# A change to a kernel

A Trainium2 kernel in raw Bass. Each change is traced through the code before it is run; then its result is given, and at the end why.

## The inputs

From the reference program:

~~~python
D_MODEL = 1024
BATCH = 1
SEQ = 512
DEPTH = 1
DEC_BATCH = 8
DEC_SEQ = 1
PAST_LEN = 4096
PAGE_SIZE = 128
MIX = D_MODEL
RET_WIDTH = MIX // 2
RET_HEADS = 4
RET_DK = RET_WIDTH // RET_HEADS
RET_DV = RET_WIDTH // RET_HEADS
RET_CHUNK = 128
CONV_WIDTH = MIX - RET_WIDTH
CONV_K = 3
IN_COLS = 4 * RET_WIDTH + 3 * CONV_WIDTH
ROPE_BASE = 10000.0
PEER_HEADS = 8
PEER_NKEYS = 128
PEER_NEXPERTS = PEER_NKEYS * PEER_NKEYS
PEER_DKEY = 256
PEER_HALF = PEER_DKEY // 2
PEER_TOPK = 16
PEER_BLOCK = 128
N_MOD = 6
EPS = 1e-6
kernel_name = "hybrid_retention_shortconv_peer_step"
_drawn_inputs = setup_inputs
def setup_inputs(seed: int = 0) -> dict:
    key = jax.random.key(seed)
    ks = jax.random.split(key, 24)
    f32 = jnp.float32
    nrm = lambda k, shape, s: jax.random.normal(k, shape, f32) * s
    D = D_MODEL
    return {
        "x_prompt": nrm(ks[0], (BATCH, SEQ, D), 1.0),
        "x_sample": nrm(ks[1], (DEC_BATCH, DEC_SEQ, D), 1.0),
        "c_prompt": nrm(ks[2], (BATCH, D), 1.0),
        "c_sample": nrm(ks[3], (DEC_BATCH, D), 1.0),
        "state_ret": nrm(ks[4], (DEPTH, DEC_BATCH, RET_HEADS, RET_DK, RET_DV), 0.5),
        "cache_conv": nrm(ks[5], (DEPTH, DEC_BATCH, CONV_K - 1, CONV_WIDTH), 1.0),
        "w_ada": nrm(ks[6], (DEPTH, D, N_MOD * D), 0.5 * D ** -0.5),
        "b_ada": nrm(ks[7], (DEPTH, N_MOD * D), 0.01),
        "g_pre1": 1.0 + nrm(ks[8], (DEPTH, D), 0.05),
        "g_post1": 1.0 + nrm(ks[9], (DEPTH, D), 0.05),
        "g_pre2": 1.0 + nrm(ks[10], (DEPTH, D), 0.05),
        "g_post2": 1.0 + nrm(ks[11], (DEPTH, D), 0.05),
        "w_in": nrm(ks[12], (DEPTH, D, IN_COLS), D ** -0.5),
        "w_out": nrm(ks[13], (DEPTH, MIX, D), MIX ** -0.5),
        "conv_w": nrm(ks[14], (DEPTH, CONV_K, CONV_WIDTH), CONV_K ** -0.5),
        "conv_b": nrm(ks[15], (DEPTH, CONV_WIDTH), 0.01),
        "w_q": nrm(ks[16], (DEPTH, D, PEER_HEADS * PEER_DKEY), D ** -0.5),
        "sub_keys": nrm(ks[17], (DEPTH, PEER_HEADS, 2, PEER_NKEYS, PEER_HALF), PEER_HALF ** -0.5),
        "u_tab": nrm(ks[18], (DEPTH, PEER_NEXPERTS, D), D ** -0.5),
        "v_tab": nrm(ks[19], (DEPTH, PEER_NEXPERTS, D), PEER_HEADS ** -0.5),
    }
def setup_inputs(seed=0):
    import zlib
    import numpy as np
    out = dict(_drawn_inputs(seed))
    spreads = {}
    factors = {'g_post2': 3.875, 'conv_b': 3.468}
    for name, (base, spread) in spreads.items():
        noise = np.random.default_rng([zlib.crc32(name.encode()), seed]).standard_normal(out[name].shape)
        drawn = base * np.exp(spread * noise) if base else spread * noise
        out[name] = __import__('jax').numpy.asarray(drawn.astype(out[name].dtype))
    for name, factor in factors.items():
        out[name] = (out[name] * factor).astype(out[name].dtype)
    return out
~~~

## The kernel

This version passes the check below. Parts that the changes do not touch are left out, as marked.

~~~python
from contextlib import ExitStack
import numpy as np
import concourse.bass as bass
from concourse import mybir
F32 = mybir.dt.float32
F32R = mybir.dt.float32r
U32 = mybir.dt.uint32
ALU = mybir.AluOpType
ACT = mybir.ActivationFunctionType
AX = mybir.AxisListType
P = 128
D = 1024
KD = D // P
SEQ = 512
NS = 8
T = SEQ + NS
TH = T // 2
RH = 4
CHUNKS = SEQ // P
CK = 3
PAST = 4096
EPS = 1e-6
WC = 256
WB = WC // P
NSLOT = 3
PH = 8
NK = 128
TOPK = 16
HK = PH * TOPK
TT = 112
TILES = -(-T // TT)
ND = (TILES - 1) * TT
TG = T - ND
CH = TT // 4
NCH = ND // CH
GB = 4
NGRP = NK // GB
AHEAD = NK
SCATTERED = 2
CLEARS = 16
LOWEST = -3.0e38
ADA, WIN, WOUT, WQ = "ada", "in", "out", "q"
ADA_AT = [part * KD // WB for part in (0, 2, 5, 6)]
def weight_loads():
    order = [(ADA, n) for n in range(ADA_AT[1])]
    for group in (0, 1, 2, 3, 5, 6, 4):
        order += [(WIN, group * 2 + n) for n in range(2)]
    order += [(ADA, n) for n in range(ADA_AT[1], ADA_AT[2])]
    order += [(WOUT, n) for n in range(D // WC)]
    order += [(ADA, n) for n in range(ADA_AT[2], ADA_AT[3])]
    order += [(WQ, n) for n in range(2 * PH * P // WC)]
    return order
def build(nc, xT, cT, w_ada, b_ada, gains, w_in, w_out, w_q, keysT, utab, vtab, s0, conv_s, conv_w,
# ... lines 54 to 56 left out
    with outer:
        def sb(stack, name, shape, dt=F32, side="left"):
            return stack.enter_context(nc.sbuf_tensor(name, shape, dt, side=side))
        def sem(name):
            return outer.enter_context(nc.semaphore(name))
# ... lines 62 to 66 left out
        co = sb(outer, "co", [P, 4, KD, 1 + NS])
        tsm = sb(outer, "tsm", [P, KD, NS])
        rs = sb(outer, "rs", [P, T])
        ones, ident, iota = cst[:, 0, :], cst[:, 1, :], cst[:, 2, :]
        ps = outer.enter_context(nc.psum_tensor("ps", [P, 8, 512], F32))
        def pair(n):
            return ps[:, 2 * n:2 * n + 2, 0:TH]
        def halves(ap):
            return ap.rearrange("p (a b) -> p a b", a=2)
        def residual(note, await_step, m, slot, x_ok):
            rs_of_samples = rs[:, SEQ:T].unsqueeze(1).to_broadcast([P, KD, NS])
            await_step(note(nc.vector.tensor_tensor(tsm[:], m[:, :, SEQ:T], rs_of_samples, ALU.mult)))
            await_step(note(nc.vector.tensor_tensor(tsm[:], tsm[:], co[:, slot, :, 1:1 + NS], ALU.mult)))
            nc.vector.tensor_tensor(x[:, :, SEQ:T], x[:, :, SEQ:T], tsm[:], ALU.add)
            scaled = []
            for k in range(KD + 1):
                if k < KD:
                    scaled.append(note(nc.vector.tensor_tensor(m[:, k, 0:SEQ], m[:, k, 0:SEQ], rs[:, 0:SEQ],
                                                               ALU.mult)))
                if k:
                    await_step(scaled[k - 1])
                    nc.vector.scalar_tensor_tensor(
                        x[:, k - 1, 0:SEQ], m[:, k - 1, 0:SEQ], co[:, slot, k - 1, 0:1], x[:, k - 1, 0:SEQ],
                        ALU.mult, ALU.add).then_inc(x_ok, 1)
# ... lines 91 to 94 left out
        io = dict(xT=xT, cT=cT, b_ada=b_ada, gains=gains, keysT=keysT, utab=utab, vtab=vtab, s0=s0,
                  conv_s=conv_s, conv_w=conv_w, trig=trig, decay=decay, kdecay=kdecay, consts=consts,
                  starts=starts, yT=yT, ret_p=ret_p, conv_p=conv_p, ret_s=ret_s, conv_so=conv_so,
                  gates=gates_dram, cleared=sem("cleared"))
# ... lines 99 to 103 left out
def mixer_stage(nc, sem, sb, pair, halves, residual, on_chip, hh, hl, qp, io, w_dram):
    x, h, mod, cst, gain, co, tsm, rs, ps = on_chip
    ones, ident = cst[:, 0, :], cst[:, 1, :]
    stack = ExitStack()
    with stack:
# ... lines 109 to 194 left out
        RING = 3
        SUMS = 3
        def read_of(m):
            for start, s in ((Q2, qp_ok), (M0, m_ok), (B0, conv_ok), (X0, u_ok), (C0, cg_ok), (G0, g_ok),
                             (Q0, rot_mul)):
                if m >= start:
                    return s, m - start + 1
        ROWS_1, ROWS_2, ROWS_3 = ADA_AT[1:]
        SPLIT_ROWS = ROWS_1 + 2 * RH
# ... lines 204 to 219 left out
        N_IN, V_AT = 14, 4
        IN_AT = ROWS_1
        HEADS_AT = IN_AT + N_IN
        OUT_AT = HEADS_AT + 2 * RH
        Q_AT = OUT_AT + D // WC
        MIXED = 1 + KD
        SECOND = MIXED + RH
        ADA_BANKS = (((0, 1), 2, 0), ((7,), 7, WC), ((0,), 2, 0))
        def ada_part(n):
            return 0 if n < ROWS_1 else 1 if n < ROWS_2 else 2
        with nc.Block() as block:
            @block.sync
            def _(sp):
                sp.dma_start(cs[:], io["cT"]).then_inc(in_c, 16)
                def load(n):
                    kind, at = order[n]
                    if n >= NSLOT:
                        last = n - NSLOT
                        if last in split:
                            sp.wait_ge(wl_ok, split.index(last) + 1)
                        else:
                            sp.wait_ge(mod_mm, rows_at[last] + 1)
                    sp.dma_start(wr[:, n % NSLOT], w_dram[kind][at]).then_inc(w_slot[n % NSLOT], 16)
                load(0)
                sp.dma_start(x[:], io["xT"]).then_inc(in_x, 16)
                sp.dma_start(cst[:], io["consts"]).then_inc(in_cst, 16)
                for n in range(1, NSLOT):
                    load(n)
                for dst, name in ((bad[:], "b_ada"), (gain[:], "gains"), (cw[:], "conv_w"),
                                  (exs[:, :, 0:CK - 1, :], "conv_s"), (kde[:], "kdecay")):
                    sp.dma_start(dst, io[name]).then_inc(in_misc, 16)
                for n in range(NSLOT, len(order)):
                    load(n)
                    c = n - OUT_AT
                    if c == 0:
                        sp.wait_ge(blank_ok, 1)
                    if 0 <= c < CLEARS:
                        size = NGRP * 2 * SCATTERED // CLEARS
                        i, g = divmod(c * size, NGRP)
                        wide = TT // CH // 2
                        sp.dma_start(io["gates"][g:g + size, :, i * wide:(i + 1) * wide]
                                     .rearrange("g p c a t -> p g (c a t)"),
                                     blank[:].unsqueeze(1).to_broadcast([P, size, TT * GB // 2])).then_inc(io["cleared"], 16)
                    if n == ROWS_1 + 2:
                        sp.dma_start(tg[:], io["trig"]).then_inc(in_trig, 16)
                    if n == ROWS_1 + 6:
                        for hd in range(2):
                            sp.dma_start(dec[:, hd, :], io["decay"][hd]).then_inc(in_dec[hd], 16)
                        sp.dma_start(state, io["s0"]).then_inc(in_state, 16)
                    if n == ROWS_1 + 14:
                        sp.wait_ge(rot_mul, 2 * RH)
                        sp.dma_start(sel, io["starts"]).then_inc(in_sel, 16)
# ... lines 272 to 277 left out
                def weights():
                    n = done[0]
                    done[0] += 1
                    pe.wait_ge(w_slot[n % NSLOT], 16 * (n // NSLOT + 1))
                    return n % NSLOT
                def parts():
                    done[0] += 1
                    i = halved[0]
                    halved[0] += 1
                    pe.wait_ge(wl_ok, i + 1)
                    return i % 2
# ... lines 289 to 320 left out
                def ada_step(first=False):
                    if not first:
                        ada_turn()
                    ada_product()
                def norm_sums(k, ready, count):
                    pe.wait_ge(ready, count)
                    for a in range(2):
                        last = nc.tensor.matmul(pair(SUMS)[:, a, :], ones, mix[:, k, a * TH:(a + 1) * TH],
                                                start=(k == 0), stop=(k == KD - 1))
                    if k == KD - 1:
                        last.then_inc(ss_mm, 1)
# ... lines 332 to 352 left out
                def all_read():
                    for m in range(max(0, made[0] - RING), made[0]):
                        pe.wait_ge(*read_of(m))
# ... lines 356 to 448 left out
                def behind(b):
                    if b:
                        norm_sums(b - 1, m_ok, b)
# ... lines 452 to 469 left out
                def copy_rows(count):
                    for _ in range(count):
                        n = row[0]
                        row[0] += 1
                        banks = ADA_BANKS[ada_part(n)][0]
                        act.wait_ge(mod_mm, n + 1)
                        some = slice(0, (2 if n < SPLIT_ROWS else 1) * (1 + NS))
                        nc.scalar.activation(rows[some, n % 2, :], ps[some, banks[n % len(banks)], 0:WC], ACT.Copy)\
                            .then_inc(row_ok, 1)
                def high(i):
                    n = split[i]
                    act.wait_ge(w_slot[n % NSLOT], 16 * (n // NSLOT + 1))
                    if i >= 2:
                        act.wait_ge(*used[i - 2])
                    nc.scalar.activation(wh[:, i % 2], wr[:, n % NSLOT], ACT.Copy).then_inc(wh_ok, 1)
                def root(n):
                    act.wait_ge(ms_ok, n)
                    nc.scalar.activation(rs[:], rs[:], ACT.Sqrt).then_inc(rt_ok, 1)
                def high_h(n, shift):
                    base = (n - 1) * (1 + KD)
                    act.wait_ge(hk_ok, base + 1)
                    nc.scalar.activation(hh[:, :, SEQ:T], tsm[:], ACT.Copy).then_inc(hh_ok, 1)
                    for k in range(KD):
                        act.wait_ge(hk_ok, base + k + 2)
                        nc.scalar.activation(hh[:, k, 0:SEQ], h[:, k, 0:SEQ], ACT.Identity,
                                             bias=mod[:, shift * KD + k, 0:1]).then_inc(hh_ok, 1)
# ... lines 496 to 555 left out
                def high_rows(hd):
                    act.wait_ge(ret_ok, hd + 1)
                    nc.scalar.activation(hh[:, hd], mix[:, hd], ACT.Copy).then_inc(hh_ok, 1)
# ... lines 559 to 596 left out
            @block.gpsimd
            def _(pool):
                nc.gpsimd.memset(ext[:, :, 0:CK - 1], 0.0).then_inc(zero_ok, 1)
                nc.gpsimd.memset(blank[:], 0.0).then_inc(blank_ok, 1)
                for n in range(2 * RH):
                    pool.wait_ge(rot_mul, n + 1)
                    nc.gpsimd.tensor_tensor(qk[:, n // RH, n % RH, :], mix[:, n % 2, :], mix[:, 2 + n % 2, :],
                                            ALU.add).then_inc(rot_ok, 1)
                pool.wait_ge(in_state, 16)
                for hd in range(RH):
                    nc.gpsimd.tensor_scalar(state[:, :, hd, :], state[:, :, hd, :], 1.0 - 2.0 ** (-5 - hd),
                                            None, ALU.mult).then_inc(s0_ok, 1)
                pool.wait_ge(u_ok, RH)
                pool.wait_ge(in_misc, 16 * 5)
                pool.dma_start(io["conv_p"], ext[:, :, SEQ:SEQ + CK - 1]).then_inc(stored, 16)
                pool.dma_start(io["conv_so"], exs[:, :, 1:CK, :]).then_inc(stored, 16)
                pool.wait_ge(hc_ok, 1)
                nc.gpsimd.tensor_tensor(hl[:, RH:KD], mix[:, RH:KD], hh[:, RH:KD].bitcast(F32), ALU.subtract)\
                    .then_inc(hd_ok, 1)
                for hd in range(2, RH):
                    pool.wait_ge(pr_ok, CHUNKS * (hd - 1))
                    pool.dma_start(dec[:, hd % 2, :], io["decay"][hd]).then_inc(in_dec[hd], 16)
                pool.wait_ge(st_ok, RH)
                pool.dma_start(io["ret_p"], so[:]).then_inc(stored, 16)
                pool.wait_ge(sn_ok, NS)
                pool.dma_start(io["ret_s"], state).then_inc(stored, 16)
                pool.wait_ge(stored, 16 * 4)
            @block.vector
            def _(dve):
                done = [0]
                def note(ins):
                    done[0] += 1
                    ins.then_inc(steps, 1)
                    return done[0]
                def await_step(n):
                    dve.wait_ge(steps, n)
                def link(ins):
                    await_step(note(ins))
                def low(i):
                    dve.wait_ge(wh_ok, i + 1)
                    nc.vector.tensor_tensor(wl[:, i % 2], wr[:, split[i] % NSLOT], wh[:, i % 2].bitcast(F32),
                                            ALU.subtract).then_inc(wl_ok, 1)
                def coefficients(slot, part, g):
                    m = mod[:, part * KD:(part + 1) * KD, :]
                    gb = gain[:, g, :].unsqueeze(2).to_broadcast([P, KD, 1 + NS])
                    if part % 3 == 1:
                        link(nc.vector.scalar_tensor_tensor(co[:, slot], m, 1.0, gb, ALU.add, ALU.mult))
                    else:
                        link(nc.vector.tensor_tensor(co[:, slot], m, gb, ALU.mult))
                def mod_part(part):
                    lo, hi = ADA_AT[part] * WB, ADA_AT[part + 1] * WB
                    bank, col = ADA_BANKS[part][1:]
                    dve.wait_ge(turn_mm, part + 1)
                    sums = ps[:, bank, col:col + (hi - lo) * (1 + NS)].rearrange("p (b s) -> p b s", s=1 + NS)
                    nc.vector.tensor_tensor(mod[:, lo:hi, :], sums,
                                            bad[:, lo:hi].unsqueeze(2).to_broadcast([P, hi - lo, 1 + NS]), ALU.add)\
                        .then_inc(mod_ok, 1)
                    dve.wait_ge(mod_ok, part + 1)
                def inverse_rms(n):
                    dve.wait_ge(ss_mm, n)
                    nc.vector.tensor_scalar(halves(rs[:]), pair(SUMS), 1.0 / D, EPS, ALU.mult, ALU.add)\
                        .then_inc(ms_ok, 1)
                    dve.wait_ge(rt_ok, n)
                    link(nc.vector.reciprocal(rs[:], rs[:]))
                def modulated(n, slot, shift, first_high):
# ... lines 662 to 666 left out
                    for k in range(KD + 2):
                        if k < KD:
                            nc.vector.scalar_tensor_tensor(h[:, k, 0:SEQ], x[:, k, 0:SEQ], co[:, slot, k, 0:1],
                                                           rs[:, 0:SEQ], ALU.mult, ALU.mult).then_inc(hk_ok, 1)
                        if k == 1:
                            dve.wait_ge(hh_ok, first_high + 1)
# ... lines 673 to 683 left out
                nc.vector.tensor_tensor(both[:], ident[0:2 * (1 + NS), 0:1 + NS],
                                        ident[0:2 * (1 + NS), 1 + NS:2 * (1 + NS)], ALU.add).then_inc(both_ok, 1)
                for i in range(ROWS_1 - 1):
                    low(i)
# ... lines 688 to 696 left out
                for i in range(N_IN):
# ... lines 698 to 725 left out
                    if i >= V_AT + 8:
# ... lines 727 to 738 left out
                        for b in range(WB * (i - V_AT - 8), WB * (i - V_AT - 7)):
                            y = halves(mix[:, RH + b, :])
                            dve.wait_ge(proj_mm, B0 + b + 1)
                            nc.vector.tensor_tensor(y, pair((B0 + b) % RING), y, ALU.mult).then_inc(conv_ok, 1)
                low(HEADS_AT)
                for hd in range(RH):
# ... lines 745 to 761 left out
                def low_rows(hd):
                    dve.wait_ge(hh_ok, MIXED + hd + 1)
                    nc.vector.tensor_tensor(hl[:, hd], mix[:, hd], hh[:, hd].bitcast(F32), ALU.subtract)\
                        .then_inc(hl_ok, 1)
# ... lines 766 to 786 left out
                inverse_rms(2)
                residual(note, await_step, scr, 1, x1_ok)
                low(Q_AT)
                inverse_rms(3)
# ... lines 791 to 795 left out
def peer_stage(nc, sem, sb, pair, halves, residual, on_chip, hh, hl, packed, qp, io):
    x, h, mod, cst, gain, co, tsm, rs, ps = on_chip
    ones, ident, iota = cst[:, 0, :], cst[:, 1, :], cst[:, 2, :]
    starts, widths = cst[0:TT, 3, 0:TOPK], cst[0:TT, 3, TOPK:TOPK + 8]
    ROW = [TOPK // (r + 1) for r in range(TOPK)]
    AT = [sum(ROW[:r]) for r in range(TOPK)]
    NC = sum(ROW)
    NW, NH, NA, NV, NL, NG, NE = 3, 3, 2, 3, 3, 8, 2
    LEAD = 2
    NP, FIRST_PAIR = 4, 2
    PARTS = GB
    FIRST_LOW = 3
    A_TILE = 16
    EVERY = 9
    LAST = 2 * NK
    GCH = 16
    G0 = 8
    OH = 4
    SPREAD = TILES - 1 - SCATTERED
    BATCHES = SPREAD * TT // OH
    B0 = 67
    def score_block(i):
        return A_TILE * i
    def exp_block(i):
        return A_TILE * i + 13
    def batches(m):
        return min(BATCHES, max(0, (m - B0) * 5 // 4))
    def batches_of(m):
        return range(batches(m - 1), batches(m))
    def store_at(c):
        last = -(-(c + 1) * CH // OH)
        return next(m for m in range(NK) if batches(m) >= last) + 6
    def summed(n):
        return 0 if n < G0 else min(HK, -(-(n - G0 + 1) * HK // (NK - G0 - 1)))
    stack, early = ExitStack(), ExitStack()
    with stack:
# ... lines 832 to 842 left out
        on_q = qp[:].rearrange("p j t -> p (j t)")
# ... lines 844 to 846 left out
        def raw(m):
            j, at = divmod(m - NK, 2)
            return us[:, m % NW] if j < FIRST_PAIR else pairs[:, j % NP, at]
        def landed(m):
            j = (m - NK) // 2
            if j < FIRST_PAIR:
                return w_in[m % NW], 16 * (m // NW + 1)
            return v_in[j % NP], 16 * PARTS * ((j - FIRST_PAIR) // NP + 1)
# ... lines 855 to 871 left out
        quarter = start[:].bitcast(U32)
        pt = sb(early, "pt", [P, SPREAD, 3, TT])
        ga, eq = (on_q[:, n * NE * OH * P:(n + 1) * NE * OH * P].rearrange("p (e t n) -> p e t n", e=NE, t=OH)
                  for n in range(2))
        stage = sb(early, "stage", [P, 2, NK, CH])
        early.close()
        aa = sb(stack, "aa", [P, NV, GB, ND])
        gt = sb(stack, "gt", [P, NV, NCH, GB, CH])
        ch = sb(stack, "ch", [P, NL, ND], F32R)
        cl = sb(stack, "cl", [P, NL, ND], F32R)
        fg = sb(stack, "fg", [TG, D])
        ag = sb(stack, "ag", [TG, HK])
        acc = h
        squares = qp[:, 0:KD, :]
        in_keys = sem("in_keys")
        w_in = [sem(f"w_in{n}") for n in range(NW)]
        v_in = [sem(f"v_in{n}") for n in range(NP)]
        uh_ok = sem("uh_ok")
        ul_ok = sem("ul_ok")
        w_mm = sem("w_mm")
        a_ok = sem("a_ok")
        a_kept = [sem(f"a_kept{n}") for n in range(NA)]
        s_mm = sem("s_mm")
        s_ok = sem("s_ok")
        steps = sem("peer_dve")
        settled = sem("settled")
        best_ok = sem("best_ok")
# ... lines 899 to 903 left out
        eq_ok = sem("eq_ok")
        g_mm = sem("gate_mm")
        g_ok = sem("gate_ok")
        kept = [sem(f"kept{c}") for c in range(2)]
        aa_in = [sem(f"aa_in{n}") for n in range(NV)]
        g_in = [sem(f"g_in{n}") for n in range(NV)]
        c_ok = sem("c_ok")
        ch_ok = sem("ch_ok")
        cl_ok = sem("cl_ok")
        ag_in = [sem(f"ag_in{n}") for n in range(HK // GCH)]
        vg_in = [sem(f"vg_in{n}") for n in range(NG)]
        fg_ok = sem("fg_ok")
        f_mm = sem("f_mm")
        f_ok = sem("f_ok")
        fsq_ok = sem("fsq_ok")
        ft_mm = sem("ft_mm")
        fss_mm, fms_ok, frt_ok = (sem(n) for n in ("fss_mm", "fms_ok", "frt_ok"))
        y_ok = sem("y_ok")
        y_out = sem("y_out")
        def stored(n):
            return a_kept[n % NA], 32 * (n // NA + 1)
        products = io["ahead"].rearrange("n p t -> (n p t)")
        rows_of_a = products.rearrange("(g p t) -> g p t", p=P, t=GB * T)
        with nc.Block() as block:
            @block.sync
            def _(sp):
                def load(m):
                    if m >= NW:
                        sp.wait_ge(ul_ok, m - NW + 1)
                    src = io["utab"][m].rearrange("p k e -> p (k e)") if m < NK else io["vtab"][:, m - NK, :]
                    sp.dma_start(us[:, m % NW], src).then_inc(w_in[m % NW], 16)
                def load_pair(j):
                    if j < FIRST_PAIR + NP:
                        sp.wait_ge(w_mm, NK)
                    else:
                        sp.wait_ge(ul_ok, NK + 2 * (j - NP + 1))
                    for part in range(PARTS):
                        n, at = divmod(part, PARTS // 2)
                        columns = slice(at * 2 * D // PARTS, (at + 1) * 2 * D // PARTS)
                        sp.dma_start(pairs[:, j % NP, n, columns], io["vtab"][:, 2 * j + n, columns])\
                            .then_inc(v_in[j % NP], 16)
                def keep(m):
                    to, at = rows_of_a[m // GB], m % GB
                    sp.wait_ge(a_ok, m + 1)
                    for low, high, base in ((0, ND, 0), (ND, T, GB * ND)):
                        width = high - low
                        sp.dma_start(to[:, base + at * width:base + (at + 1) * width], a[:, m % NA, low:high])\
                            .then_inc(a_kept[m % NA], 16)
                def store(c):
                    sp.wait_ge(g_ok, -(-(c + 1) * CH // OH))
                    sp.dma_start(io["gates"][:, :, SCATTERED * TT // CH + c].rearrange("g p a t -> p g (a t)"),
                                 stage[:, c % 2].rearrange("p (g a) t -> p g (a t)", a=GB)).then_inc(kept[c % 2], 16)
                def coefficients(q):
                    if q == 0:
                        for i in range(SCATTERED):
                            sp.wait_ge(scattered[i], 16 * HK)
                        for c in range(2):
                            sp.wait_ge(kept[c], 16 * (SPREAD * TT // CH // 2))
                    if q >= NV:
                        sp.wait_ge(cl_ok, (q - NV + 1) * GB)
                    for n in range(GB * q, GB * (q + 1)):
                        sp.wait_ge(*stored(n))
                    for at in range(PARTS):
                        sp.dma_start(aa[:, q % NV, at], rows_of_a[q][:, at * ND:(at + 1) * ND])\
                            .then_inc(aa_in[q % NV], 16)
                    for at in range(PARTS):
                        some = slice(at * NCH // PARTS, (at + 1) * NCH // PARTS)
                        sp.dma_start(gt[:, q % NV, some], io["gates"][q, :, some]).then_inc(g_in[q % NV], 16)
# ... lines 972 to 981 left out
                        for q in range(NV):
                            coefficients(q)
                for m in range(NK + 2 * FIRST_PAIR - 6, NK):
                    keep(m)
                for j in range(FIRST_PAIR, FIRST_PAIR + NP):
                    load_pair(j)
                for n in range(NK):
                    q, j = (n + 2) // GB + NV - 1, n // 2 + NP
                    if n % GB == GB - 2 and NV <= q < NGRP:
                        coefficients(q)
                    if n % 2 and FIRST_PAIR + NP <= j < NK // 2:
                        load_pair(j)
                for k in range(0, KD, 2):
                    sp.wait_ge(y_ok, k + 2)
                    sp.dma_start(io["yT"][:, k:k + 2], x[:, k:k + 2]).then_inc(y_out, 16)
                sp.wait_ge(y_out, 16 * KD // 2)
            @block.tensor
            def _(pe):
                def scores(i, first, past):
                    tile = slice(i * TT, min(T, (i + 1) * TT))
                    rows = tile.stop - tile.start
                    for m in range(first, past):
                        if i or m >= 2:
                            pe.wait_ge(s_ok, i * 4 + m - 1)
                        for j in range(4 * m, 4 * m + 4):
                            last = nc.tensor.matmul(ps[0:rows, m % 2, (j % 4) * NK:(j % 4 + 1) * NK], qp[:, j, tile],
                                                    keys[:, j, :], start=True, stop=True)
                        last.then_inc(s_mm, 1)
                def turn():
                    pe.wait_ge(pick_ok, TILES - 1)
                    pe.wait_ge(s_ok, 4 * TILES)
                    for i in range(SPREAD):
                        for j in range(3):
                            src = gate[:, SCATTERED + i, :] if j == 2 else spread[:, i, j, :]
                            last = nc.tensor.transpose(ps[:, i, j * TT:(j + 1) * TT], src, ident[0:TT, 0:TT])
                        last.then_inc(pt_mm, 1)
                def matrices(b):
                    pe.wait_ge(eq_ok, b + 1)
                    if b >= 2:
                        pe.wait_ge(g_ok, b - 1)
                    else:
                        pe.wait_ge(pt_ok, SPREAD)
                    for t in range(OH):
                        last = nc.tensor.matmul(ps[:, b % 2, t * P:(t + 1) * P], ga[:, b % NE, t, :],
                                                eq[:, b % NE, t, :], start=True, stop=True)
                    last.then_inc(g_mm, 1)
# ... lines 1028 to 1053 left out
                for n in range(NK):
                    m = NK + n
                    pe.wait_ge(ul_ok, m + 1)
                    pe.wait_ge(cl_ok, n + 1)
                    for k in range(KD):
                        hi, lo = (w[:, m % NH, k * P:(k + 1) * P] for w in (uh, ul))
                        for q, (w, r) in enumerate(((hi, cl), (hi, ch), (lo, ch))):
                            last = nc.tensor.matmul(ps[:, k, 0:ND], w, r[:, n % NL, :],
                                                    start=(n == 0 and q == 0), stop=(n == NK - 1 and q == 2))
                        if n == NK - 1:
                            last.then_inc(f_mm, 1)
                    if n < NK - 1:
                        last.then_inc(w_mm, 1)
                pe.wait_ge(fg_ok, HK)
                for k in range(KD):
                    pe.wait_ge(f_ok, k // 4 + 1)
                    pe.wait_ge(fsq_ok, k // 4 + 1)
                    last = nc.tensor.transpose(ps[:, k // 4, k % 4 * TG:(k % 4 + 1) * TG], fg[:, k * P:(k + 1) * P],
                                               ident[0:TG, 0:TG])
                    if k % 4 == 3:
                        last.then_inc(ft_mm, 1)
                pe.wait_ge(f_ok, 4)
                pe.wait_ge(fsq_ok, KD + 2)
                for k in range(KD):
                    for half in range(2):
                        last = nc.tensor.matmul(pair(1)[:, half, :], ones, squares[:, k, half * TH:(half + 1) * TH],
                                                start=(k == 0), stop=(k == KD - 1))
                last.then_inc(fss_mm, 1)
            @block.scalar
            def _(act):
                def high(m):
                    act.wait_ge(*landed(m))
                    if m >= NH:
                        act.wait_ge(w_mm, m - NH + 1)
                    nc.scalar.activation(uh[:, m % NH], raw(m), ACT.Copy).then_inc(uh_ok, 1)
                def gelu(m):
                    act.wait_ge(w_mm, m + 1)
                    if m >= NA:
                        act.wait_ge(*stored(m - NA))
                    nc.scalar.activation(halves(a[:, m % NA]), pair(1 + m % 3), ACT.Gelu_apprx_tanh).then_inc(a_ok, 1)
                def scores(i, first, past):
                    if i and first == 0:
                        act.wait_ge(pick_ok, i)
                    for m in range(first, past):
                        act.wait_ge(s_mm, i * 4 + m + 1)
                        rows = min(TT, T - i * TT)
                        nc.scalar.activation(s[0:rows, 4 * m:4 * m + 4, :], ps[0:rows, m % 2, :]
                                             .rearrange("p (j n) -> p j n", n=NK), ACT.Copy).then_inc(s_ok, 1)
                def exponential(i):
                    act.wait_ge(best_ok, i + 1)
                    nc.scalar.activation(ex[:], ex[:], ACT.Exp).then_inc(ex_ok, 1)
# ... lines 1105 to 1117 left out
                def high_coefficients(n):
                    act.wait_ge(c_ok, n + 1)
                    if n >= NL:
                        act.wait_ge(w_mm, NK + n - NL + 1)
                    nc.scalar.activation(ch[:, n % NL], aa[:, n // GB % NV, n % GB], ACT.Copy).then_inc(ch_ok, 1)
                for m in range(LEAD):
                    high(m)
                scores(0, 0, 4)
                for m in range(LAST):
# ... lines 1127 to 1132 left out
                    if m == B0 - 1:
                        for i in range(SPREAD):
                            act.wait_ge(pt_mm, i + 1)
                            nc.scalar.activation(pt[:, i], ps[:, i, 0:3 * TT].rearrange("p (j t) -> p j t", j=3),
                                                 ACT.Copy).then_inc(pt_ok, 1)
                    for i in range(TILES):
                        if i and m == score_block(i):
                            scores(i, 0, 2)
                        if i and m == score_block(i) + 1:
                            scores(i, 2, 4)
                        if m == exp_block(i):
                            exponential(i)
                    if 0 <= m + LEAD - NK + 1 < NK:
                        high_coefficients(m + LEAD - NK + 1)
                act.wait_ge(fg_ok, HK)
                for k in range(KD):
                    act.wait_ge(f_mm, k + 1)
                    nc.scalar.activation(squares[:, k, 0:ND], ps[:, k, 0:ND], ACT.Square).then_inc(fsq_ok, 1)
                for q in range(2):
                    act.wait_ge(ft_mm, q + 1)
                    nc.scalar.activation(squares[:, 4 * q:4 * q + 4, ND:T],
                                         ps[:, q, 0:4 * TG].rearrange("p (k t) -> p k t", k=4), ACT.Square)\
                        .then_inc(fsq_ok, 1)
                act.wait_ge(fms_ok, 1)
                nc.scalar.activation(rs[:], rs[:], ACT.Sqrt).then_inc(frt_ok, 1)
                act.wait_ge(frt_ok, 1)
            @block.gpsimd
            def _(pool):
                gates = io["gates"].rearrange("g p c a t -> (g p c a t)").unsqueeze(1)
                words = products.unsqueeze(1)
                values = io["vtab"].rearrange("a b d -> (a b) d")
                pool.wait_ge(io["cleared"], 16 * CLEARS)
                for i, hd in [(0, hd) for hd in range(4)] + [(1 - n % 2, n // 2 + 4 * (n % 2)) for n in range(PH)]\
                        + [(1, hd) for hd in range(4, PH)]:
                    pool.wait_ge(pick_ok, i + 1)
                    if hd:
                        pool.wait_ge(scattered[i], 16 * TOPK * hd)
                    for r in range(hd * TOPK, (hd + 1) * TOPK):
                        nc.gpsimd.indirect_dma_start(
                            out=gates, out_offset=bass.IndirectOffsetOnAxis(ap=where[:, i, r:r + 1], axis=0),
                            in_=gate[:, i, r:r + 1], in_offset=None, compute_op=ALU.add).then_inc(scattered[i], 16)
                pool.wait_ge(pick_ok, TILES)
                pool.wait_ge(g_ok, BATCHES)
                for m in range(NK - NA, NK):
                    pool.wait_ge(*stored(m))
                for r in range(-GCH, HK):
                    if r + GCH < HK:
                        at = r + GCH
                        nc.gpsimd.indirect_dma_start(
                            out=ag[:, at:at + 1], out_offset=None, in_=words,
                            in_offset=bass.IndirectOffsetOnAxis(ap=where[0:TG, TILES - 1, at:at + 1], axis=0))\
                            .then_inc(ag_in[at // GCH], 16)
                    if r >= 0:
                        if r >= NG:
                            pool.wait_ge(fg_ok, r - NG + 1)
                        nc.gpsimd.indirect_dma_start(
                            out=vg[:, r % NG, :], out_offset=None, in_=values,
                            in_offset=bass.IndirectOffsetOnAxis(ap=row[0:TG, r:r + 1], axis=0))\
                            .then_inc(vg_in[r % NG], 16)
            @block.vector
            def _(dve):
                done = [0]
                lows = [0]
                calls = [0]
                sums = [0]
                def step(ins):
                    done[0] += 1
                    ins.then_inc(steps, 1)
                    return done[0]
                def await_step(n):
                    dve.wait_ge(steps, n)
                def settle():
                    dve.wait_ge(steps, done[0])
                    dve.sem_inc(settled, 1)
                def low():
                    m = lows[0]
                    lows[0] += 1
                    dve.wait_ge(uh_ok, m + 1)
                    nc.vector.tensor_tensor(ul[:, m % NH], raw(m), uh[:, m % NH].bitcast(F32), ALU.subtract)\
                        .then_inc(ul_ok, 1)
                    for b in batches_of(m - 1):
                        one_hots(b)
# ... lines 1215 to 1225 left out
                def between(n=1):
                    calls[0] += n
                    if calls[0] >= EVERY:
                        calls[0] = 0
                        low()
                def choose(i):
# ... lines 1232 to 1320 left out
                    between(8)
                    await_step(done[0] - 1)
                    step(nc.vector.tensor_reduce(pick[:, 0, :], work, AX.X, ALU.add))
                    await_step(done[0] - 1)
                    step(nc.vector.tensor_tensor(start[:], start[:], over[:], ALU.add))
                    settle()
# ... lines 1327 to 1363 left out
                    at = token[0:TT, 0:1] if i == TILES - 1 else token[0:TT, 1:2]
                    nc.vector.tensor_scalar(where[:, i, :], flat[:], at, None, ALU.add).then_inc(pick_ok, 1)
                def coefficients(n):
                    q, at = divmod(n, GB)
                    dve.wait_ge(aa_in[q % NV], 16 * PARTS * (q // NV + 1))
                    dve.wait_ge(g_in[q % NV], 16 * PARTS * (q // NV + 1))
                    c = aa[:, q % NV, at].rearrange("p (c t) -> p c t", t=CH)
                    nc.vector.tensor_tensor(c, c, gt[:, q % NV, :, at, :], ALU.mult).then_inc(c_ok, 1)
                def low_coefficients(n):
                    dve.wait_ge(ch_ok, n + 1)
                    nc.vector.tensor_tensor(cl[:, n % NL], aa[:, n // GB % NV, n % GB], ch[:, n % NL].bitcast(F32),
                                            ALU.subtract).then_inc(cl_ok, 1)
                def gathered():
                    r = sums[0]
                    sums[0] += 1
                    if r % GCH == 0:
                        part = slice(r, r + GCH)
                        dve.wait_ge(ag_in[r // GCH], 16 * GCH)
                        step(nc.vector.tensor_tensor(ag[:, part], ag[:, part], gate[0:TG, TILES - 1, part], ALU.mult))
                        await_step(done[0])
                    dve.wait_ge(vg_in[r % NG], 16 * (r // NG + 1))
                    if r:
                        dve.wait_ge(fg_ok, r)
                    nc.vector.scalar_tensor_tensor(fg[:], vg[:, r % NG, :], ag[:, r:r + 1], fg[:],
                                                   ALU.mult, ALU.add).then_inc(fg_ok, 1)
                step(nc.vector.tensor_tensor(rs[:, 0:P], ident, iota, ALU.mult))
                await_step(done[0])
                step(nc.vector.tensor_reduce(token[:, 0:1], rs[:, 0:P], AX.X, ALU.add))
                await_step(done[0])
                step(nc.vector.tensor_scalar(token[:, 1:2], token[:, 0:1], float(CH), None, ALU.is_ge))
                for c in range(2, TT // CH):
                    await_step(done[0])
                    step(nc.vector.scalar_tensor_tensor(token[:, 1:2], token[:, 0:1], float(c * CH), token[:, 1:2],
                                                        ALU.is_ge, ALU.add))
                await_step(done[0])
                step(nc.vector.scalar_tensor_tensor(token[:, 1:2], token[:, 1:2], float((GB - 1) * CH), token[:, 0:1],
                                                    ALU.mult, ALU.add))
# ... lines 1401 to 1407 left out
                    n = m - NK
                    if n == -LEAD:
                        dve.wait_ge(kept[0], 16 * (SPREAD * TT // CH // 2))
                        dve.wait_ge(kept[1], 16 * (SPREAD * TT // CH // 2))
                        nc.vector.memset(fg[:], 0.0)
                    if 0 <= n + LEAD < NK:
                        coefficients(n + LEAD)
                    low()
                    if 0 <= n + 1 < NK:
                        low_coefficients(n + 1)
                    while n >= 0 and sums[0] < summed(n):
                        gathered()
                for k in range(KD):
                    dve.wait_ge(fsq_ok, k + 1)
                    nc.vector.tensor_copy(acc[:, k, 0:ND], ps[:, k, 0:ND]).then_inc(f_ok, 1)
                for q in range(2):
                    dve.wait_ge(fsq_ok, KD + q + 1)
                    nc.vector.tensor_copy(acc[:, 4 * q:4 * q + 4, ND:T],
                                          ps[:, q, 0:4 * TG].rearrange("p (k t) -> p k t", k=4)).then_inc(f_ok, 1)
                dve.wait_ge(fss_mm, 1)
                nc.vector.tensor_scalar(halves(rs[:]), pair(1), 1.0 / D, EPS, ALU.mult, ALU.add).then_inc(fms_ok, 1)
                dve.wait_ge(frt_ok, 1)
                await_step(step(nc.vector.reciprocal(rs[:], rs[:])))
                residual(step, await_step, acc, 3, y_ok)
def kernel(**inputs):
    from concourse import bacc
    from concourse.bass_utils import run_bass_kernel_spmd
    f32 = np.float32
    a = {k: np.asarray(v) for k, v in inputs.items()}
    laid = {}
    def rows_to_partitions(m):
        return np.ascontiguousarray(m.reshape(-1, P, m.shape[-1]).transpose(1, 0, 2))
    def columns(w):
        return np.ascontiguousarray(w.reshape(KD, P, -1, WC).transpose(2, 1, 0, 3))
    tokens = np.concatenate([a["x_prompt"][0], a["x_sample"][:, 0]])
    laid["xT"] = rows_to_partitions(tokens.T)
# ... lines 1444 to 1447 left out
        np.stack([a[n][0].reshape(KD, P) for n in ("g_pre1", "g_post1", "g_pre2", "g_post2")]).transpose(2, 0, 1))
# ... lines 1449 to 1458 left out
    half = P // 2
# ... lines 1460 to 1475 left out
    laid["consts"] = np.ascontiguousarray(np.stack(
        [np.ones((P, P)), np.eye(P), np.tile(np.arange(P), (P, 1)), rows]).transpose(1, 0, 2).astype(f32))
    laid["starts"] = np.repeat(np.eye(P, dtype=f32)[:, P - NS:, None], P, 2)
    nc = bacc.Bacc("TRN2", target_bir_lowering=False, num_devices=1)
    args = {k: nc.dram_tensor(k, v.shape, F32, kind="ExternalInput").ap() for k, v in laid.items()}
    outs = {"yT": (P, KD, T), "ret_p": (P, RH, P), "conv_p": (P, RH, CK - 1), "ret_s": (P, NS, RH, P),
            "conv_so": (P, RH, CK - 1, NS)}
    args |= {k: nc.dram_tensor(k, v, F32, kind="ExternalOutput").ap() for k, v in outs.items()}
    args["gates_dram"] = nc.dram_tensor("gates_dram", (NGRP, P, NCH, GB, CH), F32, kind="Internal").ap()
    args["ahead_dram"] = nc.dram_tensor("ahead_dram", (AHEAD, P, T), F32, kind="Internal").ap()
# ... lines 1486 to 1494 left out
~~~

## The check

Each version is built for the chip and then run in the instruction-level simulator with its race detector on. The run must end, and the outputs must be finite and agree with the reference within bounds. A version can fail by a data race, a semaphore race, a deadlock, NaN or inf, wrong values, a read of memory that it has not written, or a refusal by the build. The simulator fills memory that was never written with NaN and refuses most reads of bytes that still belong to an earlier tile.

## Change 1, to the kernel above

~~~diff
--- before.py
+++ after.py
@@ -881,8 +881,13 @@
         cl = sb(stack, "cl", [P, NL, ND], F32R)
         fg = sb(stack, "fg", [TG, D])
         ag = sb(stack, "ag", [TG, HK])
+        gr = sb(stack, "gr", [TG, 1])
+        dr = sb(stack, "dr", [TT, ND // TT])
         acc = h
         squares = qp[:, 0:KD, :]
+        gathered_squares = on_q[0:TG, KD * T:KD * T + D]
+        TP = SEQ - ND
+        ON_POOL = (0, 2, 4)
         in_keys = sem("in_keys")
         w_in = [sem(f"w_in{n}") for n in range(NW)]
         v_in = [sem(f"v_in{n}") for n in range(NP)]
@@ -913,12 +918,20 @@
         ag_in = [sem(f"ag_in{n}") for n in range(HK // GCH)]
         vg_in = [sem(f"vg_in{n}") for n in range(NG)]
         fg_ok = sem("fg_ok")
+        gms_ok = sem("gms_ok")
+        grt_ok = sem("grt_ok")
+        fn_ok = sem("fn_ok")
         f_mm = sem("f_mm")
         f_ok = sem("f_ok")
         fsq_ok = sem("fsq_ok")
+        sum_ok = sem("sum_ok")
         ft_mm = sem("ft_mm")
-        fss_mm, fms_ok, frt_ok = (sem(n) for n in ("fss_mm", "fms_ok", "frt_ok"))
+        fss_mm, fms_ok, frt_ok, fr_ok = (sem(n) for n in ("fss_mm", "fms_ok", "frt_ok", "fr_ok"))
+        fb_mm = sem("fb_mm")
+        frs_ok = sem("frs_ok")
+        t_ok = sem("t_ok")
         y_ok = sem("y_ok")
+        yp_ok = sem("yp_ok")
         y_out = sem("y_out")
         def stored(n):
             return a_kept[n % NA], 32 * (n // NA + 1)
@@ -991,10 +1004,13 @@
                         coefficients(q)
                     if n % 2 and FIRST_PAIR + NP <= j < NK // 2:
                         load_pair(j)
-                for k in range(0, KD, 2):
-                    sp.wait_ge(y_ok, k + 2)
-                    sp.dma_start(io["yT"][:, k:k + 2], x[:, k:k + 2]).then_inc(y_out, 16)
-                sp.wait_ge(y_out, 16 * KD // 2)
+                for k in range(KD):
+                    if k in ON_POOL:
+                        sp.wait_ge(yp_ok, ON_POOL.index(k) + 1)
+                    else:
+                        sp.wait_ge(y_ok, k + 1 - len([n for n in ON_POOL if n < k]))
+                    sp.dma_start(io["yT"][:, k], x[:, k]).then_inc(y_out, 16)
+                sp.wait_ge(y_out, 16 * KD)
             @block.tensor
             def _(pe):
                 def scores(i, first, past):
@@ -1064,21 +1080,25 @@
                             last.then_inc(f_mm, 1)
                     if n < NK - 1:
                         last.then_inc(w_mm, 1)
-                pe.wait_ge(fg_ok, HK)
+                pe.wait_ge(fn_ok, 1)
+                pe.wait_ge(f_ok, 2)
+                pe.wait_ge(fsq_ok, 2)
                 for k in range(KD):
-                    pe.wait_ge(f_ok, k // 4 + 1)
-                    pe.wait_ge(fsq_ok, k // 4 + 1)
-                    last = nc.tensor.transpose(ps[:, k // 4, k % 4 * TG:(k % 4 + 1) * TG], fg[:, k * P:(k + 1) * P],
-                                               ident[0:TG, 0:TG])
-                    if k % 4 == 3:
-                        last.then_inc(ft_mm, 1)
-                pe.wait_ge(f_ok, 4)
-                pe.wait_ge(fsq_ok, KD + 2)
-                for k in range(KD):
-                    for half in range(2):
-                        last = nc.tensor.matmul(pair(1)[:, half, :], ones, squares[:, k, half * TH:(half + 1) * TH],
-                                                start=(k == 0), stop=(k == KD - 1))
+                    columns = fg[:, k * P:(k + 1) * P]
+                    nc.tensor.transpose(ps[:, 0, k * TP:(k + 1) * TP], columns[0:TP], ident[0:TP, 0:TP])
+                    last = nc.tensor.transpose(ps[:, 1, ND + k * NS:ND + (k + 1) * NS], columns[TP:TG],
+                                               ident[TP:TG, TP:TG])
+                last.then_inc(ft_mm, 1)
+                pe.wait_ge(sum_ok, 1)
+                for c in range(ND // TT):
+                    last = nc.tensor.matmul(ps[0:TT, 1, c:c + 1], squares[:, 0, c * TT:(c + 1) * TT], ones[:, 0:1],
+                                            start=True, stop=True)
                 last.then_inc(fss_mm, 1)
+                pe.wait_ge(fr_ok, 1)
+                for c in range(ND // TT):
+                    last = nc.tensor.matmul(ps[:, 1, c * TT:(c + 1) * TT], dr[:, c:c + 1].to_broadcast([TT, P]),
+                                            ident[0:TT, 0:TT], start=True, stop=True)
+                last.then_inc(fb_mm, 1)
             @block.scalar
             def _(act):
                 def high(m):
@@ -1144,18 +1164,16 @@
                             exponential(i)
                     if 0 <= m + LEAD - NK + 1 < NK:
                         high_coefficients(m + LEAD - NK + 1)
-                act.wait_ge(fg_ok, HK)
+                act.wait_ge(gms_ok, 1)
+                nc.scalar.activation(gr[:], gr[:], ACT.Sqrt).then_inc(grt_ok, 1)
                 for k in range(KD):
                     act.wait_ge(f_mm, k + 1)
                     nc.scalar.activation(squares[:, k, 0:ND], ps[:, k, 0:ND], ACT.Square).then_inc(fsq_ok, 1)
-                for q in range(2):
-                    act.wait_ge(ft_mm, q + 1)
-                    nc.scalar.activation(squares[:, 4 * q:4 * q + 4, ND:T],
-                                         ps[:, q, 0:4 * TG].rearrange("p (k t) -> p k t", k=4), ACT.Square)\
-                        .then_inc(fsq_ok, 1)
                 act.wait_ge(fms_ok, 1)
-                nc.scalar.activation(rs[:], rs[:], ACT.Sqrt).then_inc(frt_ok, 1)
-                act.wait_ge(frt_ok, 1)
+                nc.scalar.activation(dr[:], dr[:], ACT.Sqrt).then_inc(frt_ok, 1)
+                act.wait_ge(fb_mm, 1)
+                nc.scalar.activation(rs[:, 0:ND], ps[:, 1, 0:ND], ACT.Copy).then_inc(frs_ok, 1)
+                act.wait_ge(frs_ok, 1)
             @block.gpsimd
             def _(pool):
                 gates = io["gates"].rearrange("g p c a t -> (g p c a t)").unsqueeze(1)
@@ -1189,6 +1207,10 @@
                             out=vg[:, r % NG, :], out_offset=None, in_=values,
                             in_offset=bass.IndirectOffsetOnAxis(ap=row[0:TG, r:r + 1], axis=0))\
                             .then_inc(vg_in[r % NG], 16)
+                for n, k in enumerate(ON_POOL):
+                    pool.wait_ge(t_ok, k + 1)
+                    nc.gpsimd.tensor_tensor(x[:, k, 0:ND], x[:, k, 0:ND], acc[:, k, 0:ND], ALU.add).then_inc(yp_ok, 1)
+                pool.wait_ge(yp_ok, len(ON_POOL))
             @block.vector
             def _(dve):
                 done = [0]
@@ -1417,18 +1439,56 @@
                         low_coefficients(n + 1)
                     while n >= 0 and sums[0] < summed(n):
                         gathered()
+                step(nc.vector.tensor_tensor(gathered_squares, fg[:], fg[:], ALU.mult))
+                await_step(done[0])
+                step(nc.vector.tensor_reduce(gr[:], gathered_squares, AX.X, ALU.add))
+                await_step(done[0])
+                nc.vector.tensor_scalar(gr[:], gr[:], 1.0 / D, EPS, ALU.mult, ALU.add).then_inc(gms_ok, 1)
+                dve.wait_ge(grt_ok, 1)
+                step(nc.vector.reciprocal(gr[:], gr[:]))
+                await_step(done[0])
+                nc.vector.tensor_scalar(fg[:], fg[:], gr[:], None, ALU.mult).then_inc(fn_ok, 1)
+                for k in range(2):
+                    dve.wait_ge(f_mm, k + 1)
+                    nc.vector.tensor_copy(acc[:, k, 0:ND], ps[:, k, 0:ND]).then_inc(f_ok, 1)
+                for k in range(1, KD):
+                    dve.wait_ge(fsq_ok, k + 1)
+                    last = nc.vector.tensor_tensor(squares[:, 0, 0:ND], squares[:, 0, 0:ND], squares[:, k, 0:ND],
+                                                   ALU.add)
+                    if k < KD - 1:
+                        await_step(step(last))
+                last.then_inc(sum_ok, 1)
+                dve.wait_ge(ft_mm, 1)
+                step(nc.vector.tensor_tensor(
+                    acc[:, :, ND:SEQ], ps[:, 0, :].rearrange("p (k t) -> p k t", k=KD),
+                    co[:, 3, :, 0:1].to_broadcast([P, KD, TP]), ALU.mult))
+                step(nc.vector.tensor_tensor(tsm[:], ps[:, 1, ND:SEQ].rearrange("p (k t) -> p k t", k=KD),
+                                             co[:, 3, :, 1:1 + NS], ALU.mult))
+                dve.wait_ge(fss_mm, 1)
+                nc.vector.tensor_scalar(dr[:], ps[0:TT, 1, 0:ND // TT], 1.0 / D, EPS, ALU.mult, ALU.add)\
+                    .then_inc(fms_ok, 1)
+                await_step(done[0])
+                nc.vector.tensor_tensor(x[:, :, ND:SEQ], x[:, :, ND:SEQ], acc[:, :, ND:SEQ], ALU.add)
+                dve.wait_ge(frt_ok, 1)
+                nc.vector.reciprocal(dr[:], dr[:]).then_inc(fr_ok, 1)
+                nc.vector.tensor_tensor(x[:, :, SEQ:T], x[:, :, SEQ:T], tsm[:], ALU.add)
+                dve.wait_ge(fb_mm, 1)
+                def scaled(k):
+                    m, scale = (acc[:, k, 0:ND], ps[:, 1, 0:ND]) if k < 2 else (ps[:, k, 0:ND], rs[:, 0:ND])
+                    if k == 2:
+                        dve.wait_ge(frs_ok, 1)
+                    nc.vector.scalar_tensor_tensor(acc[:, k, 0:ND], m, co[:, 3, k, 0:1], scale,
+                                                   ALU.mult, ALU.mult).then_inc(t_ok, 1)
+                def added(k):
+                    if k in ON_POOL:
+                        return
+                    dve.wait_ge(t_ok, k + 1)
+                    nc.vector.tensor_tensor(x[:, k, 0:ND], x[:, k, 0:ND], acc[:, k, 0:ND], ALU.add).then_inc(y_ok, 1)
                 for k in range(KD):
-                    dve.wait_ge(fsq_ok, k + 1)
-                    nc.vector.tensor_copy(acc[:, k, 0:ND], ps[:, k, 0:ND]).then_inc(f_ok, 1)
-                for q in range(2):
-                    dve.wait_ge(fsq_ok, KD + q + 1)
-                    nc.vector.tensor_copy(acc[:, 4 * q:4 * q + 4, ND:T],
-                                          ps[:, q, 0:4 * TG].rearrange("p (k t) -> p k t", k=4)).then_inc(f_ok, 1)
-                dve.wait_ge(fss_mm, 1)
-                nc.vector.tensor_scalar(halves(rs[:]), pair(1), 1.0 / D, EPS, ALU.mult, ALU.add).then_inc(fms_ok, 1)
-                dve.wait_ge(frt_ok, 1)
-                await_step(step(nc.vector.reciprocal(rs[:], rs[:])))
-                residual(step, await_step, acc, 3, y_ok)
+                    scaled(k)
+                    if k:
+                        added(k - 1)
+                added(KD - 1)
 def kernel(**inputs):
     from concourse import bacc
     from concourse.bass_utils import run_bass_kernel_spmd
~~~

### Trace

**Step 1. The diff, hunk by hunk.**
- Tiles: `gr` [72, 1] and `dr` [112, 4] are added; `gathered_squares` names `on_q[0:72, 4160:5184]`; `TP` = 64; `ON_POOL` = (0, 2, 4).
- Semaphores: `gms_ok`, `grt_ok`, `fn_ok`, `sum_ok`, `fr_ok`, `fb_mm`, `frs_ok`, `t_ok`, `yp_ok`.
- Sync: eight stores of `x[:, k]`, waiting on `yp_ok` or `y_ok`.
- TensorE: the `fg_ok` wait goes; transposes to banks 0 and 1, four sum matmuls and four broadcast matmuls into bank 1.
- ScalarE: the `fg_ok` wait goes; Sqrt on `gr`, eight Squares, Sqrt on `dr`, Copy of bank 1 to `rs`.
- GpSimd: three adds into `x`.
- VectorE: norm of `fg`, copies of banks 0 and 1, square sums, scaling, additions.

**Step 2. Shapes.** TILES = 5, ND = 448, TG = 72. Bank 0 takes `k * TP` up to 512 columns. Bank 1 takes 448 + 8k, up to 512. `ident[TP:TG, TP:TG]` starts at partition 64, as `columns[TP:TG]` does, so the row tiles agree. The two row tiles write different banks. The sum matmul gives [112, 1] from K = 128. The broadcast gives `dr[j, c]` on all 128 partitions, since `ident` picks row j. These values are right.

**Step 3. Does `gathered_squares` meet live bytes?** `squares` ends at 8·520 = 4160, where the new name begins. `qp` holds at least 16 blocks of 520, so 5184 fits. What else lies on `on_q` is partly in lines left out. `ga` and `eq` end at 2048. VectorE writes the new name after every gather has been consumed in its own program, and ScalarE's Squares wait on `gms_ok`, which follows. The region is written by the multiplication before the reduction reads it, with `await_step(done[0])` between.

**Step 4. Store counts.** For k = 1, 3, 5, 6, 7 the waits are `y_ok` 1, 2, 3, 4, 5, matching five `added` calls. For k = 0, 2, 4 they are `yp_ok` 1, 2, 3. The `x` additions for columns 448 to 519 come before the first `t_ok` on VectorE, so both paths follow them. `y_out` ends at 128, eight stores of 16. No cycle appears: `fn_ok` leads to `ft_mm`; `sum_ok` to `fss_mm`, `fms_ok`, `frt_ok`, `fr_ok`, `fb_mm`, `frs_ok`, each produced without needing a later one.

**Step 5. Operand rules.** `scaled(0)` takes `acc` from SBUF and bank 1; `scaled(2)` takes bank 2 and `rs`. Each has one PSUM tensor input. GpSimd touches only `x` and `acc`, both SBUF. Growth is a few bytes per partition.

**Step 6. Who finishes `fg` before its first new read?** The writer is `nc.vector.scalar_tensor_tensor(fg[:], ..., fg[:], ...).then_inc(fg_ok, 1)`. The reader is `step(nc.vector.tensor_tensor(gathered_squares, fg[:], fg[:], ALU.mult))`. Inside `gathered`, `dve.wait_ge(fg_ok, r)` stands before each next use: r = 1 waits for 1, r = 64 for 64, r = 127 for 127. The last write raises `fg_ok` to 128. The waits for 128 were `pe.wait_ge(fg_ok, HK)` and `act.wait_ge(fg_ok, HK)`, and both are removed. GpSimd waits for at most 127 − 8 + 1 = 120. No printed line waits for 128.

**Step 7. Does something between them order the pair?** `summed(126)` = ceil(119·128/119) = 128, so the last gather falls in trip n = 126. Trip n = 127 calls `low()`; `coefficients` and `low_coefficients` are past their range. `low()` waits on `uh_ok`, at 256 if one block is taken per trip. ScalarE raises that from `high(255)`, which waits on the landed weights and on `w_mm` 253. That count comes from TensorE at n = 124, which needs `cl_ok` 125 and `ul_ok` 253, all earlier than the last gather. So `uh_ok` carries nothing about `fg_ok` 128. The loop header is left out, yet any `low()` there has no wait on `fg_ok` or `steps`.

**Step 8. Is queue order on VectorE enough?** The Trainium skill's VectorE page says that the drain does not make a same-engine read after write safe, and names a semaphore or an intervening instruction as measured remedies. The intervening `low()` may therefore hide stale data on silicon, but an order by semaphore is still absent. The kernel's own style does not lean on intervening work: `residual` issues product k and still calls `await_step(scaled[k - 1])`. Under a detector that wants a wait, the read of `fg` races with the write r = 127, on every schedule.

**Step 9. Bank 1 after `sum_ok`.** TensorE starts `ps[0:TT, 1, c:c + 1]` once `sum_ok` is 1. VectorE, after the same increment and `ft_mm`, reads bank 0 and then `ps[:, 1, ND:SEQ]`. The bytes are disjoint, and start clears bits, not data, so values survive. Does anything keep the engines apart in the bank? `fss_mm` is waited for only after that read is issued, so nothing does. The Trainium skill's PSUM page puts a collision at bank and quadrant whichever columns are touched.

**Step 10. Reads by two engines.** VectorE's copies of banks 0 and 1 now wait on `f_mm`, where they waited on `fsq_ok`; ScalarE's Squares read the same banks on the same signal. After `fb_mm`, ScalarE's Copy and `scaled(0)` both read bank 1. The same page counts two reads as a collision. Whether the simulator reports it is not shown.

**Step 11. Other same-engine pairs.** `gr`, `dr` and `squares` are each separated by `await_step` or a round trip. `acc[:, 0]` from the early copy is settled through `fr_ok` and `fb_mm`. `acc` and `tsm` for the tail wait at `await_step(done[0])`. These close.

**Step 12. Forecast.** The arithmetic and counts hold. The first thing met is the read of `fg` with no wait for `fg_ok` 128, independent of schedule; the unordered bank 1 accesses come after it. A data race is expected. The doubt is whether the detector accepts VectorE order with one instruction between.

Verdict before the run: it fails with a data race (chance of passing: 23 in 100).

### Result

The version failed with a data race.

~~~text
RaceCondition: Single-core race (core 0)
READ(fg) without proper synchronization with prior op WRITE(fg) which is DVE instruction #2105, but this READ is only synchronized with DVE instructions through #2102.
Prior Instruction I-22501 : DVE TensorScalarPtr wait:S[fg_ok]>=127 out=[dt.float32@fg_set:[[1024, 72], [1, 1024]]] in=[dt.float32@qp_set+7168:[[8320, 72], [1, 1024]], dt.float32@ag_set+127:[[128, 72], [1, 1]], dt.float32@fg_set:[[1024, 72], [1, 1024]]] op0=AluOpType.mult reverse0=False op1=AluOpType.add reverse1=False apply_transpose=False is_tensor_scalar_addr=False is_scalar_tensor_tensor=True is_tensor_tensor_scan=False negate_second_output=False  update:S[fg_ok]++1
Current Instruction I-22504 : DVE TensorTensor out=[dt.float32@qp_set+4160:[[8320, 72], [1, 1024]]] in=[dt.float32@fg_set:[[1024, 72], [1, 1024]], dt.float32@fg_set:[[1024, 72], [1, 1024]]] op=AluOpType.mult  update:S[peer_dve]++1
~~~

## Trying a fix

Step 6 found this fault. The prior write is the gather r = 127, whose own wait is `fg_ok` 127; the current read is the product into `gathered_squares`, at `qp_set+4160`. VectorE is synchronized only through #2102, short of #2105; the repair tried is to wait for `fg_ok` 128 before that read.

~~~diff
--- before.py
+++ after.py
@@ -1440,4 +1440,5 @@
                     while n >= 0 and sums[0] < summed(n):
                         gathered()
+                dve.wait_ge(fg_ok, HK)
                 step(nc.vector.tensor_tensor(gathered_squares, fg[:], fg[:], ALU.mult))
                 await_step(done[0])
~~~

The 128 gathers raise `fg_ok` to exactly `HK`, so the wait ends and orders #2105 before the product; no later instruction raises the count. ScalarE and TensorE inherit the order through `gms_ok` and `fn_ok`. No space is added. The remaining risk is a second fault behind the first: the bank 1 accesses by TensorE, ScalarE and VectorE, unordered though disjoint or both reads. A pass is more likely than not. Chance of passing: 77 in 100.

The patched version failed with a data race.

~~~text
PsumBankConflict: PSUM bank conflict (core 0): Activation READ(ps) and the earlier DVE READ(ps) both use PSUM bank 0, partitions 0-31, and nothing orders them: the earlier instruction is DVE instruction #2112 and engine Activation is only synchronized with DVE instructions through #2109. Two engines may not access one 2048-byte PSUM bank within the same 32-partition quadrant at the same time, reads included and whether or not their bytes overlap (here partitions 0-127 on DVE and 0-127 on Activation): the bank is one single-ported RAM per partition and the hardware does not arbitrate. On trn2 the NEFF runs to completion and NRT reports TRAINIUM_NC_ERROR_TYPE_PSUM_COLLISION (NRT_EXEC_COMPLETED_WITH_ERR, code 1004), a colliding read can return corrupted data and a colliding Activation or DVE write is mostly dropped; measured for every pairing of a PE write, an Activation read or write and a DVE read or write in one block, clean across quadrants and across banks. Order the two with a semaphore wait, or put them on different banks. (neuron-cc's scheduler fences such pairs, in a pass conco
~~~

### A second try, on top of the first

The first try's cause is gone; it had hidden another fault. ScalarE's Square of bank 0 and VectorE's #2112, the copy of bank 0 into `acc`, are unordered; the message is cut after this. ScalarE is synchronized through #2109, the `gms_ok` producer; #2110 to #2112 are the reciprocal, the scaling of `fg` and the copy. The change made the copy wait for `f_mm`, the Square's own signal, instead of `fsq_ok`. Restoring `fsq_ok` orders banks 0 and 1 with no new semaphore. Steps 9 and 10 found the same slip elsewhere: TensorE's sums meet VectorE's bank 1 tail read, so `fss_mm` must precede that read; ScalarE's Copy meets `scaled(0)` and `scaled(1)`, so `frs_ok` must precede both.

~~~diff
--- before.py
+++ after.py
@@ -1451,5 +1451,5 @@
                 nc.vector.tensor_scalar(fg[:], fg[:], gr[:], None, ALU.mult).then_inc(fn_ok, 1)
                 for k in range(2):
-                    dve.wait_ge(f_mm, k + 1)
+                    dve.wait_ge(fsq_ok, k + 1)
                     nc.vector.tensor_copy(acc[:, k, 0:ND], ps[:, k, 0:ND]).then_inc(f_ok, 1)
                 for k in range(1, KD):
@@ -1464,7 +1464,7 @@
                     acc[:, :, ND:SEQ], ps[:, 0, :].rearrange("p (k t) -> p k t", k=KD),
                     co[:, 3, :, 0:1].to_broadcast([P, KD, TP]), ALU.mult))
+                dve.wait_ge(fss_mm, 1)
                 step(nc.vector.tensor_tensor(tsm[:], ps[:, 1, ND:SEQ].rearrange("p (k t) -> p k t", k=KD),
                                              co[:, 3, :, 1:1 + NS], ALU.mult))
-                dve.wait_ge(fss_mm, 1)
                 nc.vector.tensor_scalar(dr[:], ps[0:TT, 1, 0:ND // TT], 1.0 / D, EPS, ALU.mult, ALU.add)\
                     .then_inc(fms_ok, 1)
@@ -1477,5 +1477,5 @@
                 def scaled(k):
                     m, scale = (acc[:, k, 0:ND], ps[:, 1, 0:ND]) if k < 2 else (ps[:, k, 0:ND], rs[:, 0:ND])
-                    if k == 2:
+                    if k == 0:
                         dve.wait_ge(frs_ok, 1)
                     nc.vector.scalar_tensor_tensor(acc[:, k, 0:ND], m, co[:, 3, k, 0:1], scale,
~~~

Each Square now precedes its copy, the sums precede the tail read, and ScalarE's Copy precedes both VectorE reads of bank 1. `fms_ok` follows the tail read in VectorE order, so `fr_ok` still guards the broadcast. No wait forms a cycle: `fsq_ok` needs only `gms_ok` and `f_mm`, `fss_mm` needs `ft_mm`'s work and `sum_ok`, and `frs_ok` needs `fb_mm`. The tail data survive the sums' start. A wrong value or another hidden conflict remains possible. Chance of passing: 85 in 100.

The patched version passed the check.

The run confirms the wait for `fg_ok` 128 and the three bank orders together; no run tested these three alone, and the patched version was not run on a chip. The patch cures both faults by real waits and gives up the overlaps within banks 0 and 1. "`fss_mm` must precede that read" is too strong: the tail read could instead come first, with TensorE's sums waiting for it. Either order also serves for the Copy.

## Why change 1 failed

For `fg`, the rule comes from the first message: a read needs a synchronisation that covers the write, and queue order on VectorE is not accepted. Before the change, `pe.wait_ge(fg_ok, HK)` guarded the transposes, the first readers of the finished `fg`.

For PSUM, the rule comes from the second message: two engines' accesses to one bank and quadrant need an order, even where both read. Before the change, `fsq_ok` ordered the copies behind the Squares, and the sums went to banks 2 and 3 behind `f_ok` 4 and `fsq_ok` 10.

On a chip, harm from the `fg` pair is unclear. The VectorE page says the drain does not make a same-engine read after write safe, but its measured cases came right with one intervening DVE op, and the `low()` of trip n = 127 likely stands between (not run). The bank conflict is a chip fault by the message's account: error 1004, and possibly corrupted reads.

The trace in hindsight. The forecast was right. Step 6 decided it by finding that no printed line waits for `fg_ok` 128; step 7 excluded an indirect order. `summed(126)` recounts to 128 and `w_mm` 253 to TensorE's n = 124.

Steps 7 and 8 rest partly on the left-out loop header, and step 3 on left-out placements. The first message's `qp_set+7168` puts `vg` slot 7 there, so the new name meets slots 4 and 5; their last reads, r = 124 and 125, are covered by the waits for 125 and 126.

The runs settle that the detector rejects VectorE order alone and, where step 10 left it open, that two reads of one bank are reported. Step 12 named only bank 1 as what comes next; the conflict reported was step 10's bank 0. Those of bank 1 in steps 9 and 10 were mended before any run reported them.

To carry over. When a change moves a read of a buffer onto the engine that writes it, check that some wait before the new read covers the last write; a wait made by that last write covers only what came before it. When a change loosens a wait before a PSUM access, or brings a new access into a bank, check that every two engines in one bank and quadrant stay ordered, reads included.
